# First full version of the sandwich-norm layer: in-projection, conformer convolution, stick-breaking attention, out-projection and gated FFN, with split float32r matmuls and interleaved emission

A Trainium2 kernel in Tile, reviewed for correctness before it was run.

## The reference

~~~python
import math
import jax, jax.numpy as jnp
from jax import lax
import numpy as np
D_MODEL = 1024
BATCH = 1
SEQ = 2048
DEPTH = 1
D_MIX = D_MODEL
CONV_CH = D_MIX // 2
CONV_GROUPS = 8
CONV_WIDTH = 31
SB_HEADS = 8
SB_HEAD_DIM = 64
SB_WIDTH = SB_HEADS * SB_HEAD_DIM
Q_BLOCK = 128
D_FF = int(math.ceil((8 * D_MODEL / 3) / 256) * 256)
IN_COLS = 2 * CONV_CH + 3 * SB_WIDTH
EPS = 1e-6
kernel_name = "hymba_conformer_stickbreaking_sandwich"
def _rmsnorm(x, g):
    xf = x.astype(jnp.float32)
    y = xf * lax.rsqrt(jnp.mean(xf * xf, axis=-1, keepdims=True) + EPS)
    return (y * g.astype(jnp.float32)).astype(x.dtype)
def _layernorm(x, g, b):
    xf = x.astype(jnp.float32)
    mu = jnp.mean(xf, axis=-1, keepdims=True)
    var = jnp.mean(jnp.square(xf - mu), axis=-1, keepdims=True)
    y = (xf - mu) * lax.rsqrt(var + EPS)
    return (y * g.astype(jnp.float32) + b.astype(jnp.float32)).astype(x.dtype)
def _conformer_conv(val, gate, conv_w, conv_b, ln_g, ln_b):
    glu = val * jax.nn.sigmoid(gate)
    padded = jnp.pad(glu, ((0, 0), (CONV_WIDTH - 1, 0), (0, 0)))
    y = lax.conv_general_dilated(
        padded, conv_w.astype(glu.dtype), window_strides=(1,), padding="VALID",
        dimension_numbers=("NWC", "WIO", "NWC"), feature_group_count=CONV_CH)
    y = y + conv_b
    y = _layernorm(y, ln_g, ln_b)
    return jax.nn.silu(y)
def _stick_breaking(q, k, v):
    B, S = q.shape[0], q.shape[1]
    scale = 1.0 / math.sqrt(SB_HEAD_DIM)
    qh = jnp.transpose(q, (0, 2, 1, 3))
    kh = jnp.transpose(k, (0, 2, 1, 3))
    vh = jnp.transpose(v, (0, 2, 1, 3))
    nb = S // Q_BLOCK
    q_blocks = jnp.transpose(qh.reshape(B, SB_HEADS, nb, Q_BLOCK, SB_HEAD_DIM), (2, 0, 1, 3, 4))
    starts = jnp.arange(nb, dtype=jnp.int32) * Q_BLOCK
    key_pos = jnp.arange(S, dtype=jnp.int32)
    def one_block(args):
        qb, t0 = args
        z = jnp.einsum("bhqd,bhkd->bhqk", qb, kh,
                       preferred_element_type=jnp.float32) * scale
        q_pos = t0 + jnp.arange(Q_BLOCK, dtype=jnp.int32)
        mask = key_pos[None, :] < q_pos[:, None]
        log_beta = jax.nn.log_sigmoid(z)
        log_1m_beta = jnp.where(mask, jax.nn.log_sigmoid(-z), 0.0)
        between = lax.cumsum(log_1m_beta, axis=3, reverse=True) - log_1m_beta
        attn = jnp.where(mask, jnp.exp(log_beta + between), 0.0)
        return jnp.einsum("bhqk,bhkd->bhqd", attn.astype(vh.dtype), vh)
    out = lax.map(one_block, (q_blocks, starts))
    out = jnp.transpose(out, (1, 0, 3, 2, 4))
    return out.reshape(B, S, SB_HEADS, SB_HEAD_DIM)
def setup_inputs(seed: int = 0) -> dict:
    key = jax.random.key(seed)
    ks = jax.random.split(key, 16)
    nrm = jax.random.normal
    def gain(k, shape):
        return 1.0 + 0.05 * nrm(k, shape, jnp.float32)
    return {
        "x": nrm(ks[0], (BATCH, SEQ, D_MODEL), jnp.float32),
        "g_pre_mix": gain(ks[1], (DEPTH, D_MODEL)),
        "w_in": nrm(ks[2], (DEPTH, D_MODEL, IN_COLS), jnp.float32) * D_MODEL ** -0.5,
        "conv_w": nrm(ks[3], (DEPTH, CONV_WIDTH, 1, CONV_CH), jnp.float32) * CONV_WIDTH ** -0.5,
        "conv_b": 0.02 * nrm(ks[4], (DEPTH, CONV_CH), jnp.float32),
        "conv_ln_g": gain(ks[5], (DEPTH, CONV_CH)),
        "conv_ln_b": 0.02 * nrm(ks[6], (DEPTH, CONV_CH), jnp.float32),
        "attn_norm_g": gain(ks[7], (DEPTH, SB_HEADS, SB_HEAD_DIM)),
        "w_out": nrm(ks[8], (DEPTH, D_MIX, D_MODEL), jnp.float32) * D_MIX ** -0.5,
        "g_post_mix": gain(ks[9], (DEPTH, D_MODEL)),
        "g_pre_ffn": gain(ks[10], (DEPTH, D_MODEL)),
        "w_gate": nrm(ks[11], (DEPTH, D_MODEL, D_FF), jnp.float32) * D_MODEL ** -0.5,
        "w_up": nrm(ks[12], (DEPTH, D_MODEL, D_FF), jnp.float32) * D_MODEL ** -0.5,
        "w_down": nrm(ks[13], (DEPTH, D_FF, D_MODEL), jnp.float32) * D_FF ** -0.5,
        "g_post_ffn": gain(ks[14], (DEPTH, D_MODEL)),
    }
def reference(x, g_pre_mix, w_in, conv_w, conv_b, conv_ln_g, conv_ln_b, attn_norm_g,
              w_out, g_post_mix, g_pre_ffn, w_gate, w_up, w_down, g_post_ffn):
    B, S, _ = x.shape
    h = x
    for l in range(DEPTH):
        a = _rmsnorm(h, g_pre_mix[l])
        u = jnp.einsum("bsd,dc->bsc", a, w_in[l])
        c_val = u[..., :CONV_CH]
        c_gate = u[..., CONV_CH:2 * CONV_CH]
        qkv = u[..., 2 * CONV_CH:].reshape(B, S, 3, SB_HEADS, SB_HEAD_DIM)
        conv_out = _conformer_conv(c_val, c_gate, conv_w[l], conv_b[l], conv_ln_g[l], conv_ln_b[l])
        attn_out = _stick_breaking(qkv[:, :, 0], qkv[:, :, 1], qkv[:, :, 2])
        attn_out = _rmsnorm(attn_out, attn_norm_g[l]).reshape(B, S, SB_WIDTH)
        mixed = jnp.concatenate([conv_out, attn_out], axis=-1)
        y = jnp.einsum("bsc,cd->bsd", mixed, w_out[l])
        h = h + _rmsnorm(y, g_post_mix[l])
        f_in = _rmsnorm(h, g_pre_ffn[l])
        gt = jnp.einsum("bsd,df->bsf", f_in, w_gate[l])
        up = jnp.einsum("bsd,df->bsf", f_in, w_up[l])
        f = jnp.einsum("bsf,fd->bsd", jax.nn.silu(gt) * up, w_down[l])
        h = h + _rmsnorm(f, g_post_ffn[l])
    return h
_drawn_inputs = setup_inputs
def setup_inputs(seed=0):
    import zlib
    import numpy as np
    out = dict(_drawn_inputs(seed))
    spreads = {}
    factors = {'conv_b': 3.474, 'conv_ln_b': 6.38}
    for name, (base, spread) in spreads.items():
        noise = np.random.default_rng([zlib.crc32(name.encode()), seed]).standard_normal(out[name].shape)
        drawn = base * np.exp(spread * noise) if base else spread * noise
        out[name] = __import__('jax').numpy.asarray(drawn.astype(out[name].dtype))
    for name, factor in factors.items():
        out[name] = (out[name] * factor).astype(out[name].dtype)
    return out
~~~

## The kernel

A first version; none has passed the check yet.

The kernel computes the whole layer on one core in two phases: the mixer in four token groups of 512, then the FFN in two halves. Every large product splits its operands into a rounded float32r part and a float32r remainder, so fast matmuls keep nearly full fp32 accuracy. Stick-breaking attention replaces the log-sum by a reversed running product of sigmoid(-z), carried from the later key blocks to the earlier ones. Generators interleave in-projection, out-projection, convolution taps and attention of neighbouring groups so that all engines stay busy.

~~~python
from contextlib import ExitStack
import concourse.bass as bass
import concourse.tile as tile
from concourse import mybir
from concourse.masks import make_identity
from concourse._compat import with_exitstack
F32 = mybir.dt.float32
F32R = mybir.dt.float32r
BF16 = mybir.dt.bfloat16
AF = mybir.ActivationFunctionType
ALU = mybir.AluOpType
AX = mybir.AxisListType
PSUM = bass.MemoryType.PSUM
DRAM = bass.MemoryType.DRAM
P = 128
S = 2048
D = 1024
KT = D // P
CH = 512
CB = CH // P
NH = 8
DH = 64
FF = 2816
NF = FF // P
G = 512
NG = S // G
TT = G // P
CW = 31
PAD = CW - 1
EPS = 1e-6
NEG = -1e30
def interleave(streams):
    live = [[s[2], i, s[0], (s[3] - s[2]) / s[1]] for i, s in enumerate(streams)]
    while live:
        e = min(live, key=lambda a: (a[0], a[1]))
        try:
            e[0] += next(e[2]) * e[3]
        except StopIteration:
            live.remove(e)
@with_exitstack
def layer_kernel(ctx: ExitStack, tc: tile.TileContext, x, g_pre_mix, w_in, conv_w, conv_b, ln_g, ln_b,
                 attn_g, w_out, g_post_mix, g_pre_ffn, w_gate, w_up, w_down, g_post_ffn, out):
    nc = tc.nc
    cp = ctx.enter_context(tc.tile_pool(name="consts", bufs=1))
    dp = ctx.enter_context(tc.tile_pool(name="scratch", bufs=1, space=DRAM))
    wp = ctx.enter_context(tc.tile_pool(name="weights", bufs=2))
    rp = ctx.enter_context(tc.tile_pool(name="rows", bufs=6))
    sp = ctx.enter_context(tc.tile_pool(name="small", bufs=4))
    id32 = cp.tile([P, P], F32, name="id32")
    make_identity(nc, id32)
    nhalf = cp.tile([P, 8], F32, name="nhalf")
    nc.gpsimd.memset(nhalf, -0.5)
    def const(name, src, shape):
        t = cp.tile(shape, F32, name=name)
        nc.sync.dma_start(t, src)
        return t
    gpm = const("gpm", g_pre_mix, [P, KT])
    gpf = const("gpf", g_pre_ffn, [P, KT])
    rstd2 = cp.tile([P, S // P], F32, name="rstd2")
    hd = [dp.tile([P, D], F32, name=f"hd{t}") for t in range(S // P)]
    def rstd_of(dst, ss, n):
        w = dst.shape[-1]
        m = sp.tile([P, 8], F32, tag="ms", name="ms")
        nc.gpsimd.tensor_scalar(m[:, 0:w], ss, 1.0 / n, EPS, ALU.mult, ALU.add)
        nc.gpsimd.tensor_tensor(dst, m[:, 0:w], nhalf[:, 0:w], ALU.pow)
    def sum_sq(ss, src):
        j = rp.tile([P, D], BF16, tag="junk", name="junk", bufs=1)
        nc.scalar.activation(j, src, AF.Square, accum_out=ss)
    def load_w(src, tag="w"):
        raw = wp.tile([P, D], F32, tag="raw", name="raw")
        nc.sync.dma_start(raw, src)
        H = wp.tile([P, D], F32R, tag="wH", name="wH")
        nc.scalar.activation(H, raw, AF.Copy)
        L = wp.tile([P, D], F32R, tag="wL", name="wL")
        nc.gpsimd.tensor_tensor(L, raw, H.bitcast(F32), ALU.subtract)
        return H, L
    def split(ps, H, L):
        nc.scalar.activation(H, ps, AF.Copy)
        nc.vector.tensor_tensor(L, ps, H.bitcast(F32), ALU.subtract)
    def split_g(ps, H, L, g):
        nc.scalar.activation(H, ps, AF.Copy, scale=g)
        nc.vector.scalar_tensor_tensor(L, ps, g, H.bitcast(F32), ALU.mult, ALU.subtract)
    def dense(pss, WH, WL, aH, aL, n=KT):
        for k in range(n):
            kc = slice(k * P, (k + 1) * P)
            for t, ps in enumerate(pss):
                nc.tensor.matmul(ps, WL[:, kc], aH[t](k), start=k == 0, stop=False)
            for t, ps in enumerate(pss):
                nc.tensor.matmul(ps, WH[:, kc], aH[t](k), start=False, stop=False)
            for t, ps in enumerate(pss):
                nc.tensor.matmul(ps, WH[:, kc], aL[t](k), start=False, stop=k == n - 1)
    def to_cols(rows, gain, pp, tag, bufs, new_tiles):
        Hs, Ls = [], []
        for hf in range(2):
            H, L = new_tiles()
            Hs.append(H)
            Ls.append(L)
        for k in range(KT):
            ps = pp.tile([P, G], F32, tag=tag, name="tps", bufs=bufs)
            for t in range(TT):
                nc.tensor.transpose(ps[:, t * P:(t + 1) * P], rows[t][:, k * P:(k + 1) * P], id32)
            split_g(ps, Hs[k // 4][:, k % 4, :], Ls[k // 4][:, k % 4, :], gain[:, k:k + 1])
            yield Hs, Ls
    with ExitStack() as A:
        cc = A.enter_context(tc.tile_pool(name="mixconsts", bufs=1))
        xp = A.enter_context(tc.tile_pool(name="acts", bufs=1))
        vp = A.enter_context(tc.tile_pool(name="conv", bufs=1))
        ap = A.enter_context(tc.tile_pool(name="attn", bufs=2))
        pp = A.enter_context(tc.tile_pool(name="psum", bufs=2, space=PSUM))
        def cconst(name, src, shape):
            t = cc.tile(shape, F32, name=name)
            nc.sync.dma_start(t, src)
            return t
        cw = cconst("cw", conv_w, [P, CB, CW])
        cb_ = cconst("cbias", conv_b, [P, CB])
        lng = cconst("lng", ln_g.partition_broadcast(P), [P, CH])
        lnb = cconst("lnb", ln_b.partition_broadcast(P), [P, CH])
        ag = cconst("ag", attn_g, [P, CB])
        gpo = cconst("gpo", g_post_mix.partition_broadcast(P), [P, D])
        idb = cc.tile([P, P], BF16, name="idb")
        make_identity(nc, idb)
        msk = cc.tile([P, P], BF16, name="msk")
        nc.gpsimd.memset(msk, NEG)
        nc.gpsimd.affine_select(msk, msk, pattern=[[1, P]], compare_op=ALU.is_ge, fill=0.0, base=0,
                                channel_multiplier=-1)
        fold = cc.tile([P, DH], F32, name="fold")
        nc.gpsimd.tensor_tensor(fold, id32[:, 0:DH], id32[:, DH:P], ALU.add)
        one = cc.tile([P, 1], F32, name="one")
        nc.gpsimd.memset(one, 1.0)
        gl = []
        for c in range(CB):
            t = vp.tile([P, PAD + G], F32, name=f"glu{c}")
            nc.gpsimd.memset(t[:, 0:PAD], 0.0)
            gl.append(t)
        qd = {}
        kd = {}
        vd = {}
        for g in range(NG):
            for p in range(CB):
                for h in (2 * p, 2 * p + 1):
                    qd[h, g] = dp.tile([2, DH, G], F32R, name=f"qd{h}_{g}")
                    kd[h, g] = dp.tile([P, G], F32R, name=f"kd{h}_{g}")
                vd[p, g] = dp.tile([P, 2, G], F32R, name=f"vd{p}_{g}")
        xs = {}
        def prep(g):
            rows = []
            for t in range(TT):
                r = rp.tile([P, D], F32, tag="row", name="xrow")
                nc.sync.dma_start(r, x[g * G + t * P:g * G + (t + 1) * P, :])
                ss = sp.tile([P, 2], F32, tag="ss", name="ss")
                sum_sq(ss[:, 0:1], r)
                rstd_of(ss[:, 1:2], ss[:, 0:1], D)
                nc.vector.tensor_scalar(r, r, ss[:, 1:2], None, ALU.mult)
                rows.append(r)
                yield 1
            def new():
                H = xp.tile([P, 4, G], F32R, tag="xH", name="xH", bufs=2)
                L = xp.tile([P, 4, G], F32R, tag="xL", name="xL", bufs=2)
                return H, L
            for r in to_cols(rows, gpm, pp, "mm", 3, new):
                xs[g] = r
                yield 1
        order = []
        for c in range(CB):
            order += [("gate", c), ("val", c)]
        for c in range(CB):
            order += [("q", c), ("k", c), ("v", c)]
        base = {"val": 0, "gate": CB, "q": 2 * CB, "k": 3 * CB, "v": 4 * CB}
        def inproj(g):
            Hs, Ls = xs[g]
            aH = [lambda k: Hs[k // 4][:, k % 4, :]]
            aL = [lambda k: Ls[k // 4][:, k % 4, :]]
            wts = [load_w(w_in[base[order[0][0]] + order[0][1]])]
            sg = None
            for n, (kind, c) in enumerate(order):
                if n + 1 < len(order):
                    nk, ncb = order[n + 1]
                    wts.append(load_w(w_in[base[nk] + ncb]))
                WH, WL = wts[n]
                ps = pp.tile([P, G], F32, tag="mm", name="inps", bufs=3)
                dense([ps], WH, WL, aH, aL)
                if kind == "gate":
                    sg = vp.tile([P, G], F32, tag="sg", name="sg", bufs=1)
                    nc.scalar.activation(sg, ps, AF.Sigmoid)
                elif kind == "val":
                    if g > 0:
                        nc.gpsimd.tensor_copy(gl[c][:, 0:PAD], gl[c][:, G:G + PAD])
                    nc.vector.tensor_tensor(gl[c][:, PAD:PAD + G], ps, sg, ALU.mult)
                elif kind == "v":
                    vs = ap.tile([P, G], F32, tag="ev", name="vs", bufs=2)
                    nc.scalar.activation(vs, ps, AF.Copy)
                    pt = pp.tile([P, TT, 2, DH], F32, tag="mm", name="vps", bufs=3)
                    for t in range(TT):
                        nc.tensor.transpose(pt[:, t, :, :].rearrange("p h d -> p (h d)"), vs[:, t * P:(t + 1) * P],
                                            id32)
                    vt = ap.tile([P, 2, TT, 2, DH], F32R, tag="vt", name="vt", bufs=1)
                    for h in range(2):
                        split(pt[:, :, h, :], vt[:, h, :, 0, :], vt[:, h, :, 1, :])
                    nc.sync.dma_start(vd[c, g].bitcast(F32), vt.rearrange("p h t l d -> p h (t l d)").bitcast(F32))
                else:
                    H = ap.tile([P, G], F32R, tag="ev", name="qkH", bufs=2)
                    L = ap.tile([P, G], F32R, tag="evL", name="qkL", bufs=2)
                    split(ps, H, L)
                    for h in range(2):
                        hp = slice(h * DH, (h + 1) * DH)
                        if kind == "q":
                            dsts = (qd[2 * c + h, g][0], qd[2 * c + h, g][1])
                        else:
                            dsts = (kd[2 * c + h, g][0:DH, :], kd[2 * c + h, g][DH:P, :])
                        nc.sync.dma_start(dsts[0].bitcast(F32), H[hp, :].bitcast(F32))
                        nc.sync.dma_start(dsts[1].bitcast(F32), L[hp, :].bitcast(F32))
                yield 1
        accs = {}
        def taps(g):
            accs[g] = []
            for c in range(CB):
                a = vp.tile([P, G], F32, tag=f"acc{c}", name="acc")
                accs[g].append(a)
                nc.vector.tensor_scalar(a, gl[c][:, 0:G], cw[:, c, 0:1], cb_[:, c:c + 1], ALU.mult, ALU.add)
                for k in range(1, CW):
                    nc.vector.scalar_tensor_tensor(a, gl[c][:, k:k + G], cw[:, c, k:k + 1], a, ALU.mult, ALU.add)
                    yield 1
        mc = {}
        def convtail(g):
            H = xp.tile([P, CB, G], F32R, tag="mcH", name="mcH")
            L = xp.tile([P, CB, G], F32R, tag="mcL", name="mcL")
            mc[g] = (H, L)
            for t in range(TT):
                ts_ = slice(t * P, (t + 1) * P)
                ps = pp.tile([P, CH], F32, tag="mm", name="lps", bufs=3)
                for c in range(CB):
                    nc.tensor.transpose(ps[:, c * P:(c + 1) * P], accs[g][c][:, ts_], id32)
                st = sp.tile([P, 6], F32, tag="st", name="st")
                nc.vector.bn_stats(st, ps)
                mv = sp.tile([P, 3], F32, tag="mv", name="mv")
                nc.vector.bn_aggr(mv[:, 0:2], st)
                rstd_of(mv[:, 2:3], mv[:, 1:2], 1)
                y = vp.tile([P, CH], F32, tag="cy", name="cy", bufs=1)
                nc.vector.scalar_tensor_tensor(y, ps, mv[:, 0:1], lng, ALU.subtract, ALU.mult)
                nc.vector.scalar_tensor_tensor(y, y, mv[:, 2:3], lnb, ALU.mult, ALU.add)
                s = vp.tile([P, CH], F32, tag="cs", name="cs", bufs=1)
                nc.scalar.activation(s, y, AF.Sigmoid)
                nc.gpsimd.tensor_tensor(s, y, s, ALU.mult)
                pt = pp.tile([P, CB, P], F32, tag="mm", name="cps", bufs=3)
                for c in range(CB):
                    nc.tensor.transpose(pt[:, c, :], s[:, c * P:(c + 1) * P], id32)
                split(pt, H[:, :, ts_], L[:, :, ts_])
                yield 1
        ma = {}
        def attn(g):
            for h in range(NH):
                p = h // 2
                QH = ap.tile([P, G], F32R, tag="QH", name="QH", bufs=1)
                QL = ap.tile([P, G], F32R, tag="QL", name="QL", bufs=1)
                for i in range(2):
                    hp = slice(i * DH, (i + 1) * DH)
                    nc.sync.dma_start(QH[hp, :].bitcast(F32), qd[h, g][0].bitcast(F32))
                    nc.sync.dma_start(QL[hp, :].bitcast(F32), qd[h, g][1].bitcast(F32))
                o = pp.tile([P, G], F32, tag="o", name="o", bufs=1)
                prev = [one] * TT
                for c in range(g, -1, -1):
                    K = ap.tile([P, G], F32R, tag="K", name="K")
                    V = ap.tile([P, G], F32R, tag="V", name="V")
                    nc.sync.dma_start(K.bitcast(F32), kd[h, c].bitcast(F32))
                    nc.sync.dma_start(V.bitcast(F32), vd[p, c][:, h % 2, :].bitcast(F32))
                    diag = c == g
                    As = []
                    for j in range(TT):
                        w = (j + 1) * P if diag else G
                        z = pp.tile([P, G], F32, tag="z", name="z")
                        js = slice(j * P, (j + 1) * P)
                        nc.tensor.matmul(z[:, 0:w], QL[:, js], K[:, 0:w], start=True, stop=False)
                        nc.tensor.matmul(z[:, 0:w], QH[:, js], K[:, 0:w], start=False, stop=not diag)
                        if diag:
                            nc.tensor.matmul(z[:, w - P:w], idb, msk, start=False, stop=True)
                        om = ap.tile([P, G + 1], F32, tag="om", name="om", bufs=6)
                        nc.scalar.activation(om[:, G - w:G], z[:, 0:w], AF.Sigmoid, scale=-0.125)
                        a = ap.tile([P, G], F32, tag="A", name="A", bufs=5)
                        nc.scalar.activation(a[:, 0:w], z[:, 0:w], AF.Sigmoid, scale=0.125)
                        r = om[:, G - w:G + 1][:, ::-1]
                        nc.gpsimd.tensor_copy(om[:, G:G + 1], prev[j])
                        nc.vector.tensor_tensor_scan(r, r, r, one, ALU.mult, ALU.bypass)
                        nc.gpsimd.tensor_tensor(a[:, 0:w], a[:, 0:w], om[:, G - w + 1:G + 1], ALU.mult)
                        prev[j] = om[:, G - w:G - w + 1]
                        As.append(a)
                        yield w
                    for b in range(TT):
                        q0 = b * P if diag else 0
                        pt = pp.tile([P, G], F32, tag="at", name="at")
                        for j in range(q0 // P, TT):
                            nc.tensor.transpose(pt[:, j * P:(j + 1) * P], As[j][:, b * P:(b + 1) * P], id32)
                        TH = ap.tile([P, G], F32R, tag="TH", name="TH")
                        TL = ap.tile([P, G], F32R, tag="TL", name="TL")
                        split(pt[:, q0:G], TH[:, q0:G], TL[:, q0:G])
                        vb = V[:, b * P:(b + 1) * P]
                        nc.tensor.matmul(o[:, q0:G], vb, TL[:, q0:G], start=diag and b == 0, stop=False)
                        nc.tensor.matmul(o[:, q0:G], vb, TH[:, q0:G], start=False, stop=c == 0 and b == TT - 1)
                        yield G - q0
                oT = ap.tile([P, G], F32, tag="oT", name="oT", bufs=1)
                nc.scalar.activation(oT, o, AF.Copy)
                if h % 2 == 0:
                    ot = ap.tile([P, TT, 2, DH], F32, tag="ot", name="ot", bufs=1)
                pf = pp.tile([P, TT, DH], F32, tag="at", name="pf")
                for j in range(TT):
                    nc.tensor.matmul(pf[:, j, :], oT[:, j * P:(j + 1) * P], fold, start=True, stop=True)
                nc.scalar.activation(ot[:, :, h % 2, :], pf, AF.Copy)
                if h % 2 == 1:
                    sq = ap.tile([P, 2 * TT, DH], F32, tag="oT", name="sq", bufs=1)
                    nc.scalar.activation(sq, ot.rearrange("p t h d -> p (t h) d"), AF.Square)
                    ss = sp.tile([P, 2, 8], F32, tag="ss8", name="ss8")
                    nc.vector.tensor_reduce(ss[:, 0, :], sq, AX.X, ALU.add)
                    rstd_of(ss[:, 1, :], ss[:, 0, :], DH)
                    o3 = ot.rearrange("p t h d -> p (t h) d")
                    nc.vector.tensor_tensor(o3, o3, ss[:, 1, :].unsqueeze(2).to_broadcast([P, 2 * TT, DH]), ALU.mult)
                    pt = pp.tile([P, G], F32, tag="at", name="po")
                    for j in range(TT):
                        nc.tensor.transpose(pt[:, j * P:(j + 1) * P], ot[:, j, :, :].rearrange("p h d -> p (h d)"),
                                            id32)
                    H = xp.tile([P, G], F32R, tag=f"maH{p}", name="maH")
                    L = xp.tile([P, G], F32R, tag=f"maL{p}", name="maL")
                    split_g(pt, H, L, ag[:, p:p + 1])
                    ma[g, p] = (H, L)
        def outproj(g):
            def half(i):
                return [lambda k: mc[g][i][:, k, :] if k < CB else ma[g, k - CB][i]]
            ys = []
            for t in range(TT):
                yt = rp.tile([P, D], F32, tag="row", name="yt")
                ys.append(yt)
            wts = [load_w(w_out[0])]
            for n in range(KT):
                if n + 1 < KT:
                    wts.append(load_w(w_out[n + 1]))
                ps = pp.tile([P, G], F32, tag="mm", name="ops", bufs=3)
                dense([ps], *wts[n], half(0), half(1))
                yT = ap.tile([P, G], F32, tag="ev", name="yT", bufs=2)
                nc.scalar.activation(yT, ps, AF.Copy)
                pt = pp.tile([P, TT, P], F32, tag="mm", name="yps", bufs=3)
                for t in range(TT):
                    nc.tensor.transpose(pt[:, t, :], yT[:, t * P:(t + 1) * P], id32)
                for t in range(TT):
                    nc.vector.tensor_copy(ys[t][:, n * P:(n + 1) * P], pt[:, t, :])
                yield 1
            for t in range(TT):
                T = g * TT + t
                y = ys[t]
                ss = sp.tile([P, 2], F32, tag="ss", name="ss")
                sum_sq(ss[:, 0:1], y)
                rstd_of(ss[:, 1:2], ss[:, 0:1], D)
                nc.vector.scalar_tensor_tensor(y, y, ss[:, 1:2], gpo, ALU.mult, ALU.mult)
                r = rp.tile([P, D], F32, tag="row", name="xr2")
                nc.sync.dma_start(r, x[T * P:(T + 1) * P, :])
                nc.vector.tensor_tensor(y, y, r, ALU.add)
                nc.sync.dma_start(hd[T], y)
                s2 = sp.tile([P, 2], F32, tag="ss", name="ss")
                sum_sq(s2[:, 0:1], y)
                rstd_of(rstd2[:, T:T + 1], s2[:, 0:1], D)
                yield 0.5
        def chain(*gens):
            for gen in gens:
                yield from gen
        for s in range(NG + 2):
            st = []
            if s < NG:
                for _ in prep(s):
                    pass
                st.append((inproj(s), 20, 0.0, 1.0))
            first = []
            nfirst = 0
            if 0 <= s - 2 < NG:
                first.append(outproj(s - 2))
                nfirst += 10
            if 0 <= s - 1 < NG:
                first.append(convtail(s - 1))
                nfirst += 4
            if first:
                st.append((chain(*first), nfirst, 0.0, 0.3))
            if s < NG:
                st.append((taps(s), CB * CW, 0.42, 1.0))
            if 0 <= s - 1 < NG:
                n = NH * (s - 1) * TT * G * 2 + NH * (10 * P + 10 * P)
                st.append((attn(s - 1), n, 0.0, 1.0))
            interleave(st)
    with ExitStack() as B:
        fc = B.enter_context(tc.tile_pool(name="ffnconsts", bufs=1))
        fa = B.enter_context(tc.tile_pool(name="ffnacts", bufs=1))
        fu = B.enter_context(tc.tile_pool(name="ffnu", bufs=2))
        pp = B.enter_context(tc.tile_pool(name="fpsum", bufs=4, space=PSUM))
        gpo2 = fc.tile([P, D], F32, name="gpo2")
        nc.sync.dma_start(gpo2, g_post_ffn.partition_broadcast(P))
        NT = 2
        HT = NT * TT
        fx = {}
        def fprep(hf):
            Hs, Ls = [], []
            for t2 in range(NT):
                rows = []
                for t in range(TT):
                    T = hf * HT + t2 * TT + t
                    r = rp.tile([P, D], F32, tag="row", name="hrow")
                    nc.sync.dma_start(r, hd[T])
                    nc.vector.tensor_scalar(r, r, rstd2[:, T:T + 1], None, ALU.mult)
                    rows.append(r)
                def new():
                    H = fa.tile([P, 4, G], F32R, tag="fH", name="fH", bufs=5)
                    L = fa.tile([P, 4, G], F32R, tag="fL", name="fL", bufs=5)
                    return H, L
                for r in to_cols(rows, gpf, pp, "dn", 4, new):
                    pass
                Hs.append(r[0])
                Ls.append(r[1])
            fx[hf] = (Hs, Ls)
        def down(u, wd, acc, first, tail):
            for tt in range(HT):
                t2, t = divmod(tt, TT)
                for e in range(2):
                    es = slice(e * G, (e + 1) * G)
                    ps = pp.tile([P, G], F32, tag="dn", name="dps")
                    n = len(u)
                    for i in range(n):
                        uH, uL = u[i]
                        DH_, DL_ = wd[i]
                        us = slice(tt * P, (tt + 1) * P)
                        nc.tensor.matmul(ps, uL[:, us], DH_[:, es], start=i == 0, stop=False)
                        nc.tensor.matmul(ps, uH[:, us], DH_[:, es], start=False, stop=False)
                        nc.tensor.matmul(ps, uH[:, us], DL_[:, es], start=False, stop=i == n - 1)
                    if first:
                        nc.vector.tensor_copy(acc[tt][:, es], ps)
                    else:
                        nc.vector.tensor_tensor(acc[tt][:, es], ps, acc[tt][:, es], ALU.add)
                if tail is not None:
                    tail(tt)
        def load_d(src):
            raw = wp.tile([P, D], F32, tag="raw", name="raw")
            nc.sync.dma_start(raw, src)
            H = fu.tile([P, D], F32R, tag="dH", name="dH", bufs=2)
            nc.scalar.activation(H, raw, AF.Copy)
            L = fu.tile([P, D], F32R, tag="dL", name="dL", bufs=2)
            nc.gpsimd.tensor_tensor(L, raw, H.bitcast(F32), ALU.subtract)
            return H, L
        for hf in range(2):
            fprep(hf)
            Hs, Ls = fx[hf]
            aH = [lambda k, t=t: Hs[t][k // 4][:, k % 4, :] for t in range(NT)]
            aL = [lambda k, t=t: Ls[t][k // 4][:, k % 4, :] for t in range(NT)]
            acc = [fa.tile([P, D], F32, tag=f"acc{t}", name=f"facc{t}") for t in range(HT)]
            def tail(tt):
                T = hf * HT + tt
                ss = sp.tile([P, 2], F32, tag="ss", name="ss")
                sum_sq(ss[:, 0:1], acc[tt])
                rstd_of(ss[:, 1:2], ss[:, 0:1], D)
                r = rp.tile([P, D], F32, tag="row", name="hr2")
                nc.sync.dma_start(r, hd[T])
                o = acc[tt]
                nc.vector.scalar_tensor_tensor(o, o, ss[:, 1:2], gpo2, ALU.mult, ALU.mult)
                nc.vector.tensor_tensor(r, r, o, ALU.add)
                nc.sync.dma_start(out[T * P:(T + 1) * P, :], r)
            pend = None
            group = []
            first = True
            for f in range(NF):
                gw = load_w(w_gate[f])
                uw = load_w(w_up[f])
                wd = load_d(w_down[f])
                pg = [pp.tile([P, G], F32, tag="gu", name="pg") for _ in range(NT)]
                dense(pg, *gw, aH, aL)
                pu = [pp.tile([P, G], F32, tag="gu", name="pu") for _ in range(NT)]
                dense(pu, *uw, aH, aL)
                uH = fu.tile([P, NT * G], F32R, tag="uH", name="uH", bufs=2)
                uL = fu.tile([P, NT * G], F32R, tag="uL", name="uL", bufs=2)
                for t in range(NT):
                    s = fu.tile([P, G], F32, tag="s", name="s")
                    nc.scalar.activation(s, pg[t], AF.Sigmoid)
                    nc.vector.tensor_tensor(s, s, pg[t], ALU.mult)
                    nc.vector.tensor_tensor(s, s, pu[t], ALU.mult)
                    nc.scalar.activation(uH[:, t * G:(t + 1) * G], s, AF.Copy)
                    nc.gpsimd.tensor_tensor(uL[:, t * G:(t + 1) * G], s, uH[:, t * G:(t + 1) * G].bitcast(F32),
                                            ALU.subtract)
                if pend is not None:
                    down(*pend, acc, first, None)
                    first = False
                pend = ([(uH, uL)], [wd])
            down(*pend, acc, first, tail)
def _layout(inputs):
    import numpy as np
    a = {k: np.asarray(v) for k, v in inputs.items()}
    def cols(w):
        w = w.reshape(KT, P, -1, P)
        return np.ascontiguousarray(w.transpose(2, 1, 0, 3)).reshape(-1, P, D)
    def part(v):
        return np.ascontiguousarray(v.reshape(-1, P).T)
    return [
        ("x", a["x"].reshape(S, D)),
        ("g_pre_mix", part(a["g_pre_mix"])),
        ("w_in", cols(a["w_in"])),
        ("conv_w", np.ascontiguousarray(a["conv_w"].reshape(CW, CB, P).transpose(2, 1, 0))),
        ("conv_b", part(a["conv_b"])),
        ("conv_ln_g", a["conv_ln_g"].reshape(CH)),
        ("conv_ln_b", a["conv_ln_b"].reshape(CH)),
        ("attn_norm_g", part(a["attn_norm_g"])),
        ("w_out", cols(a["w_out"])),
        ("g_post_mix", a["g_post_mix"].reshape(D)),
        ("g_pre_ffn", part(a["g_pre_ffn"])),
        ("w_gate", cols(a["w_gate"])),
        ("w_up", cols(a["w_up"])),
        ("w_down", a["w_down"].reshape(NF, P, D)),
        ("g_post_ffn", a["g_post_ffn"].reshape(D)),
    ]
def kernel(**inputs):
    import numpy as _np
    import concourse.bacc as _bacc
    import concourse.tile as _tile
    from concourse import mybir as _mybir
    from concourse.bass_utils import run_bass_kernel_spmd as _run
    nc = _bacc.Bacc("TRN2", target_bir_lowering=False, num_devices=1)
    arrays, args = {}, []
    for name, a in _layout(inputs):
        a = _np.ascontiguousarray(a)
        arrays[f"in_{name}_dram"] = a
        args.append(nc.dram_tensor(f"in_{name}_dram", a.shape, _mybir.dt.from_np(a.dtype), kind="ExternalInput").ap())
    args.append(nc.dram_tensor("out_0_dram", (S, D), _mybir.dt.float32, kind="ExternalOutput").ap())
    with _tile.TileContext(nc) as tc:
        layer_kernel(tc, *args)
    r = _run(nc, [arrays], core_ids=[0])
    return r.results[0]["out_0_dram"].reshape(1, S, D)
~~~

## The check

The check is the build for the chip, then a run in the instruction-level simulator with its race detector on. The run must end, and the outputs must be finite and agree with the reference within bounds. The ways it can end:

A. it passes
B. a data race: two accesses to the same memory (SBUF, PSUM or DRAM) that nothing orders, a PSUM bank conflict among them
C. a semaphore race: a wait that different increments can meet, or an increment or clear that is not ordered with a wait and can change what the wait sees
D. deadlock or hang: instructions wait on each other for ever, whether the build finds the cycle, the simulator stops, or the run times out
E. NaN or inf turns up in an output or on the way
F. wrong values: finite, but they differ from the reference by more than the check allows
G. a read of memory that was never written or still holds another tile's data, or an access out of bounds
H. the build refuses the kernel: no space, an operand or instruction that the hardware rules do not allow, or a check of the builder such as low-precision accumulation
I. the chip stops the program with an error

## The review, before the run

**Space.** Phase A needs about 210,400 bytes per partition: weights 24,576, rows 26,624, acts 65,536, conv 23,040, attn 59,584, constants and small tiles about 11,000. The Trainium skill's SBUF page gives about 208 KiB usable (212,992), so it fits by roughly 2.6 KB. Phase B needs about 208,300. PSUM is exactly full in both: `mm` 3 + `o` 1 + `z` 2 + `at` 2 = 8 banks, then `dn` 4 + `gu` 4 = 8.

**Emission order.** Dependencies follow the order of the code, so `taps(s)` must be emitted after the `val` blocks. `inproj` advances 0.05 per unit, and the eighth unit (the last `val`) leaves it at 0.40. Taps start at 0.42, so all four `gl[c]` are written first. The chain of `outproj` and `convtail` ends at 0.3, before `taps` rewrites the single-buffered `acc{c}`. `attn` first writes `maH0` at 0.25, while `outproj` stops reading `ma` near 0.17.

**Weight slots.** In steps 2 and 3, `inproj` and `outproj` share `wH`/`wL` with two slots, and each holds a prefetched tile across a yield. The order is in w0, in w1, out W0, out W1, out W2, out W3, in w2. While in w1 holds one slot, out W1 waits for the dense over W0, which does not need W1. In w2 waits for the dense over in w1, which does not need w2. With slots taken from a free pool this serialises but does not lock. A strict rotation of slots would lock.

**Other slots.** `om` has at most five live of six, including the carried `prev[j]`. `A` has four live of five. `row` has four `ys` plus one of six. `oT` and `sq` share one slot, used strictly in turn. `dH` and `uH` hold two of two.

**PSUM accumulation.** `o` is started once over all 512 columns, at the diagonal with `b == 0`; later sub-range matmuls accumulate. `z` is started over `0:w`, and the bf16 mask matmul adds to the last 128 columns. The transposes sharing a bank do not accumulate.

**Attention mathematics.** `msk` keeps NEG where f - p >= 0, which is the strict mask. Masked entries give sigmoid values 0 and 1, all finite. The reversed view runs from the carry at column G downwards. `om[:, G - w + 1:G + 1]` is therefore the exclusive product and `om[:, G - w:G - w + 1]` the next carry. In-place scan operands coincide exactly. K stacks H over L and Q is duplicated, so all four partial products appear. V stacks H and L along columns, and `fold` adds the two halves.

**Layouts.** `cols` yields [block][d, k*128 + col], matching `kc`. `part` matches the gains and the head-pair order. The 30-column history copy, the conv tap direction and the post-norm residuals match the reference.

**Uninitialised reads.** The diagonal reads only `0:w` of `a` and `q0:G` of `pt`. Both halves of `ot`, `qd`, `kd` and `vt` are written before use.

**Rules.** GpSimd touches only SBUF. Vector operations take at most one PSUM tensor. DRAM round trips use `.bitcast(F32)` on both sides, avoiding the cast that the Trainium skill's DMA page allows only on GpSimd.

**Least trust.** K, V, QH and QL reach float32r matmuls through DMAs typed F32, for example `nc.sync.dma_start(K.bitcast(F32), kd[h, c].bitcast(F32))`. The bits are already rounded, but a build check that wants every producer of such an operand to write float32r could refuse this. The next doubts are `ALU.pow` in a GpSimd `tensor_tensor`, `ALU.bypass` in the scan, the `[:, ::-1]` view, and the thin SBUF margin. All are build questions; the data flow itself holds up.

Chances: A 0.54, B 0.03, C 0.01, D 0.07, E 0.02, F 0.06, G 0.03, H 0.23, I 0.01

Forecast: A

## The result

The version passed the check.

## Why

One passing run is all that is shown, with no earlier try and no run with a part left out. The reasons below come from the printed lines, and every slip named is not run.

**Taps after the gated values.** `interleave` always resumes the stream with the smallest position. `inproj` advances by 1/20, and `order` puts the eight gate and val blocks first, so it stands near 0.40 after the last val. `(taps(s), CB * CW, 0.42, 1.0)` therefore starts after every `gl[c]` has been written. A start of 0.0 would emit the first tap after gate 0 and before val 0. In group 0 it would read columns of `glu0` never written, and in later groups it would read the previous group's values.

**Single-buffered group results.** The chain runs `outproj(s - 2)` before `convtail(s - 1)` and ends at 0.3. Reads of the old `mc` are thus emitted before the new `mc`, and reads of the old `acc{c}` before `taps(s)` writes again. `outproj` stops reading `ma` at 8/14 of 0.3, about 0.17. `attn` writes the first `maH0` after two of eight heads, at 0.25 or later.

**The carry between key blocks.** `prev[j]` points into an `om` tile of the previous block. That tile is freed only after `nc.gpsimd.tensor_copy(om[:, G:G + 1], prev[j])`, which writes the new tile. Four old tiles and one new one are live, against `bufs=6`. With four slots the new tile's first write, the sigmoid, would stand earlier in code than the copy. It would wait for a slot that only the copy could free, while the copy needs the new tile: a deadlock from group 1 on.

**The scan.** The reversed view starts at column G, the carry, and ends at `G - w`, the next carry. `om[:, G - w + 1:G + 1]` is the product over later keys only. Without the `+ 1`, each key's own factor would enter and the values would be wrong. Masked entries give factors 1 and weights 0, and a product that underflows becomes 0, so nothing becomes infinite.

**PSUM accumulation.** `start=diag and b == 0` falls on the first matmul into `o`. The blocks run from `g` downwards and `q0` is 0 there, so it covers all 512 columns. Starting once per `b` would clear the bank's written-bits and drop earlier sums. The mask matmul into `z` has `start=False` and adds onto columns already written. Transposes and `fold` products sharing a bank never accumulate.

**Space.** Phase A comes to 210,368 bytes of about 212,800, and phase B to 208,288. A seventh `row` slot of 4,096 bytes would exceed the limit. PSUM uses eight banks in each phase, so a fourth `mm` bank would not fit.

**Types.** `K.bitcast(F32)` and its companions keep both ends of each SyncE DMA float32. A float32r destination would count as a cast, which only a GpSimd DMA may do. The build accepted K, V, QH and QL as matmul operands after such DMAs, and it accepted `ALU.pow`, `ALU.bypass` and the reversed view.

**Precision.** Each split product keeps three or four of its partial products. `dense` and `down` drop only remainder times remainder, while the `z` and `o` products keep all four.

The evidence does not settle how close the outputs came to the bounds, nor which slot order the scheduler chose for `wH` and `wL`.

## On a chip

A simulator pass leaves open the accuracy of the attention weights on silicon, because the scan multiplies up to about two thousand table-evaluated sigmoids. The Trainium skill's page "ScalarE: Activation LUTs" gives sigmoid a generation budget of 40 ULP and calls its measured exp and sqrt results inside budget but far from fp32-exact. Nothing shown says how the simulator evaluates sigmoid, and no chip run is shown.

## The review in hindsight

The forecast was right, and counting decided it. The review placed every stream on the position scale of `interleave` (0.40 against 0.42, 0.17 against 0.25). It added both phases' SBUF and PSUM to real totals, and it checked that `o` is started over all 512 columns. Its largest doubts, the F32-typed DMAs and the operator choices, were build questions that the code alone could not close, and the pass closed them.

One sentence was right but came without its argument: "A strict rotation of slots would lock." Under rotation the load of out W1 would wait for the dense over in w1. That dense reads neither W1 nor w2, but it needs a `mm` tile, and tiles of one tag are first written in code order. Its `mm` tile comes after the one that the dense over out W1 writes, so each would wait for the other. The review did not trace this link through `mm`. Another slot dependence was in `om`: the review counted five of six, but did not say that the tile being freed is read by an instruction that writes the tile waiting for the slot.

## What to carry to other kernels

When generators are interleaved by fractional positions, compute the position of each buffer's last write and first read, because emission order decides which data a read depends on. When a value is carried from one tile of a tag to the next, count old and new tiles together, and where freeing the old one needs the new one's slot, check that `bufs` covers both. In a PSUM accumulation over sub-ranges, check that the one starting matmul is first. A DMA from SyncE or ScalarE that moves values already rounded to float32r should view both ends as float32, since a float32r destination counts as a cast.
